# A change to a kernel

A Trainium2 kernel in raw Bass. Each change is traced through the code before it is run; then its result is given, and at the end why.

## The inputs

From the reference program:

~~~python
D_MODEL = 1024
BATCH = 1
SEQ = 512
DEPTH = 2
DEC_BATCH = 8
DEC_SEQ = 1
PAST_LEN = 2048
PAGE_SIZE = 128
N_MIXERS = 2
N_HEADS = 8
QK_NOPE_DIM = 128
QK_ROPE_DIM = 64
QK_HEAD_DIM = QK_NOPE_DIM + QK_ROPE_DIM
V_HEAD_DIM = 128
Q_LORA_RANK = D_MODEL // 2
KV_LORA_RANK = D_MODEL // 4
ROPE_THETA = 10000.0
CONV_WIDTH = 3
D_FF = 2816
EPS = 1e-6
Q_BLOCK = 128
ATTN_SCALE = QK_HEAD_DIM ** -0.5
kernel_name = "hybrid_mla_shortconv_macaron_step"
_drawn_inputs = setup_inputs
def setup_inputs(seed: int = 0) -> dict:
    key = jax.random.key(seed)
    ks = iter(jax.random.split(key, 40))
    f32 = jnp.float32
    def w(shape, fan_in):
        return jax.random.normal(next(ks), shape, f32) * (fan_in ** -0.5)
    def gain(shape):
        return 1.0 + 0.05 * jax.random.normal(next(ks), shape, f32)
    n_pages = PAST_LEN // PAGE_SIZE
    n_used = DEC_BATCH * n_pages
    n_pool = (n_used * 5) // 4
    x_prompt = jax.random.normal(next(ks), (BATCH, SEQ, D_MODEL), f32)
    x_sample = jax.random.normal(next(ks), (DEC_BATCH, DEC_SEQ, D_MODEL), f32)
    cache_latent = jax.random.normal(next(ks), (n_pool, PAGE_SIZE, KV_LORA_RANK), f32)
    cache_krope = jax.random.normal(next(ks), (n_pool, PAGE_SIZE, QK_ROPE_DIM), f32)
    state_conv = jax.random.normal(next(ks), (DEC_BATCH, CONV_WIDTH - 1, D_MODEL), f32)
    page_table = jax.random.permutation(next(ks), n_pool)[:n_used].reshape(DEC_BATCH, n_pages).astype(jnp.int32)
    return {
        "x_prompt": x_prompt, "x_sample": x_sample,
        "cache_latent": cache_latent, "cache_krope": cache_krope, "state_conv": state_conv,
        "page_table": page_table,
        "norm_ffn1": gain((DEPTH, D_MODEL)),
        "w_ffn1_gate": w((DEPTH, D_MODEL, D_FF), D_MODEL),
        "w_ffn1_up": w((DEPTH, D_MODEL, D_FF), D_MODEL),
        "w_ffn1_down": w((DEPTH, D_FF, D_MODEL), D_FF),
        "norm_mix": gain((DEPTH, D_MODEL)),
        "norm_ffn2": gain((DEPTH, D_MODEL)),
        "w_ffn2_gate": w((DEPTH, D_MODEL, D_FF), D_MODEL),
        "w_ffn2_up": w((DEPTH, D_MODEL, D_FF), D_MODEL),
        "w_ffn2_down": w((DEPTH, D_FF, D_MODEL), D_FF),
        "w_dq": w((D_MODEL, Q_LORA_RANK), D_MODEL),
        "q_a_norm": gain((Q_LORA_RANK,)),
        "w_uq": w((Q_LORA_RANK, N_HEADS, QK_HEAD_DIM), Q_LORA_RANK),
        "w_dkv": w((D_MODEL, KV_LORA_RANK + QK_ROPE_DIM), D_MODEL),
        "kv_a_norm": gain((KV_LORA_RANK,)),
        "q_norm": gain((QK_HEAD_DIM,)),
        "k_norm": gain((QK_HEAD_DIM,)),
        "w_uk": w((KV_LORA_RANK, N_HEADS, QK_NOPE_DIM), KV_LORA_RANK),
        "w_uv": w((KV_LORA_RANK, N_HEADS, V_HEAD_DIM), KV_LORA_RANK),
        "w_o_attn": w((N_HEADS, V_HEAD_DIM, D_MODEL), N_HEADS * V_HEAD_DIM),
        "w_conv_in": w((D_MODEL, 3 * D_MODEL), D_MODEL),
        "conv_w": w((CONV_WIDTH, D_MODEL), CONV_WIDTH),
        "w_conv_out": w((D_MODEL, D_MODEL), D_MODEL),
    }
def setup_inputs(seed=0):
    import zlib
    import numpy as np
    out = dict(_drawn_inputs(seed))
    spreads = {}
    factors = {'q_a_norm': 5.504, 'q_norm': 5.68, 'k_norm': 5.401}
    for name, (base, spread) in spreads.items():
        noise = np.random.default_rng([zlib.crc32(name.encode()), seed]).standard_normal(out[name].shape)
        drawn = base * np.exp(spread * noise) if base else spread * noise
        out[name] = __import__('jax').numpy.asarray(drawn.astype(out[name].dtype))
    for name, factor in factors.items():
        out[name] = (out[name] * factor).astype(out[name].dtype)
    return out
~~~

## The kernel

This version passes the check below. Parts that the changes do not touch are left out, as marked.

~~~python
from contextlib import ExitStack
import numpy as np
import concourse.bass as bass
from concourse import mybir
F32 = mybir.dt.float32
F32R = mybir.dt.float32r
I32 = mybir.dt.int32
ALU = mybir.AluOpType
ACT = mybir.ActivationFunctionType
AX = mybir.AxisListType
P = 128
D = 1024
KD = D // P
SEQ = 512
QT = SEQ // P
DEC = 8
T = SEQ + DEC
# ... lines 18 to 20 left out
H = 8
NOPE = 128
ROPE = 64
# ... lines 24 to 39 left out
RAW = 4
UC = 1024
DOWN = (8, 8, NF - 16)
# ... lines 43 to 54 left out
class Unit:
    in_parts = ()
    def __init__(self, base, it=0, step=0):
        assert step % RAW == 0
        self.slot, self.half = base % RAW, base % 2
        self.more = (KQ - 1) * sum(1 for q in Unit.in_parts if q % RAW == self.slot and q <= base)
        self.n = base + step * it
        self.turn = base // RAW + (step // RAW) * it
class Chain:
    def __init__(self, eng, sem):
        self.eng, self.sem, self.n = eng, sem, 0
    def link(self, ins):
        self.n += 1
        ins.then_inc(self.sem, 1)
        self.eng.wait_ge(self.sem, self.n)
def build(nc, a, out, stages=("ffn0", "mla", "ffn1", "ffn2", "conv", "ffn3")):
    ctx = ExitStack()
    with ctx:
        def sb(name, shape, dt=F32, scope=ctx):
            return scope.enter_context(nc.sbuf_tensor(name, shape, dt))
        def sem(name):
# ... lines 76 to 81 stand in the diff
        ident = sb("ident", [P, P])
        ones = sb("ones", [P, P])
        gain = sb("gain", [P, 72])
        acc = sb("acc", [P, T])
        sq = sb("sq", [P, T])
# ... lines 87 to 92 stand in the diff
        latnew = sb("latnew", [DEC, CL + 1])
        mla_rows = cosr[0:KQ + 4].rearrange("p t c -> p (t c)")[:, 0:P]
        st = sb("st", [P, 11, NT])
# ... lines 96 to 98 left out
        with ExitStack() as z:
            h_hi = sb("h_hi", [P, KD * T], F32R, z)
            h_lo = sb("h_lo", [P, KD * T], F32R, z)
        with ExitStack() as z:
            with ExitStack() as y:
                sqb = sb("sqb", [P, 8, T], F32, y)
            with ExitStack() as y:
# ... lines 106 to 109 left out
        with ExitStack() as m:
# ... lines 111 to 120 left out
        with ExitStack() as m:
# ... lines 122 to 134 left out
        with ExitStack() as m:
            wuk_hi = sb("wuk_hi", [P, KC, H * NOPE + 2 * H], F32R, m)
            wuk_lo = sb("wuk_lo", [P, KC, H * NOPE + H], F32R, m)
            with ExitStack() as r:
                q_n = sb("q_n", [P, H, T], F32, r)
                q_r = sb("q_r", [P, H // 2, T], F32, r)
# ... lines 141 to 143 left out
            with ExitStack() as r:
                k_n = sb("k_n", [P, H, SEQ], F32, r)
                k_r = sb("k_r", [P, H // 2, SEQ], F32, r)
# ... lines 147 to 219 left out
        weights_in = [sem(f"weights_in{i}") for i in range(RAW)]
        unit_hi_made, unit_lo_made, unit_used = sem("unit_hi_made"), sem("unit_lo_made"), sem("unit_used")
# ... lines 222 to 235 left out
        kr_made, job_read, turned, k_post_made = (
            sem("kr_made"), sem("job_read"), sem("turned"), sem("k_post_made"))
# ... lines 238 to 243 left out
        scores_made, neg_made, exp_made, pn_made, p_turned = (
            sem("scores_made"), sem("neg_made"), sem("exp_made"), sem("pn_made"), sem("p_turned"))
# ... lines 246 to 266 left out
        stats1_made, q_stats_made, stat_copied, stat_turned, diag_made = (
            sem("stats1_made"), sem("q_stats_made"), sem("stat_copied"), sem("stat_turned"), sem("diag_made"))
# ... lines 269 to 274 stand in the diff
        cache_ones = [sem("cache_ones0"), sem("cache_ones1")]
        state_in, state_T, state_copied = sem("state_in"), sem("state_T"), sem("state_copied")
# ... lines 277 to 287 left out
        CQ, KV, UQ, UK, UV, WO = 0, 4, 8, 14, 16, 18
# ... lines 289 to 301 left out
        def load_unit(sp, un, src, n, shape):
            if not (isinstance(un.n, int) and un.n < RAW):
                sp.wait_ge(unit_lo_made, un.n - RAW + 1)
            dst = raw[:, un.slot, 0:n].rearrange("p (k c) -> p k c", k=shape)
            sp.dma_start(dst, src).then_inc(weights_in[un.slot], 16)
        def split_hi(act, un, n=UC, dst=None):
            act.wait_ge(weights_in[un.slot], 16 * (un.turn + 1 + un.more))
            if not (isinstance(un.n, int) and un.n < 2):
                act.wait_ge(unit_used, un.n - 1)
# ... lines 311 to 313 left out
            nc.scalar.copy(w_hi[:, un.half, 0:n] if dst is None else dst, src).then_inc(unit_hi_made, 1)
        def split_lo(dve, un, n=UC, dst=None):
            dve.wait_ge(unit_hi_made, un.n + 1)
            src = raw[:, un.slot, 0:n]
            if dst is None:
                nc.vector.tensor_tensor(w_lo[:, un.half, 0:n], src, w_hi[:, un.half, 0:n],
                                        ALU.subtract).then_inc(unit_lo_made, 1)
            else:
                src = src.rearrange("p (k c) -> p k c", k=KC)
                nc.vector.tensor_tensor(dst[1], src, dst[0], ALU.subtract).then_inc(unit_lo_made, 1)
# ... lines 324 to 344 left out
        def publish_dve(dve, n, k):
            dve.wait_ge(hh_made, KD * n + k + 1)
            nc.vector.scalar_tensor_tensor(out=cols(h_lo, k * T, T), in0=cols(xT, k * T, T),
                                           scalar=cols(gain, KD * GAIN[n] + k, 1), in1=cols(h_hi, k * T, T),
                                           op0=ALU.mult, op1=ALU.subtract).then_inc(h_ready, 1)
# ... lines 350 to 353 left out
            nc.vector.tensor_tensor(acc[:], acc[:], sq[:], ALU.add).then_inc(acc_done, 1)
# ... lines 355 to 360 left out
        def norm_dve(dve, n):
# ... lines 362 to 366 left out
            nc.vector.tensor_scalar(two(inv[:]), slot(3), 1.0 / D, EPS, ALU.mult, ALU.add).then_inc(ms_made, 1)
# ... lines 368 to 373 left out
        def ffn_sp(sp, i, u0):
# ... lines 375 to 386 left out
            with sp.Fori(0, 2) as it:
                for j in range(12):
                    k0 = sum(DOWN[:j % 3])
                    nk = DOWN[j % 3]
                    load_unit(sp, Unit(u0 + 2 * NF + j, it, 12),
                              dw[:, k0:k0 + nk, bass.ds((4 * it + j // 3) * P, P)], nk * P, nk)
        def ffn_pe(pe, i, u0):
            n, f0 = FFN_NORM[i], NF * FFN_AT[i]
            def gate_up(it):
                first = isinstance(it, int)
                for j in range(4):
# ... lines 398 to 409 left out
                    mm.then_inc(unit_used, 1)
# ... lines 411 to 415 left out
            with pe.Fori(0, 2) as it:
                for j in range(12):
# ... lines 418 to 429 left out
                    mm.then_inc(unit_used, 1)
        def ffn_act(act, i, u0):
            n, f0 = FFN_NORM[i], NF * FFN_AT[i]
            def gate_up(it):
                for j in range(2):
# ... lines 435 to 442 left out
                    nc.scalar.copy(cols(g_hi, (2 * it + j) * T, T), hid_t[:]).then_inc(hid_hi_made, 1)
# ... lines 444 to 459 left out
        def ffn_dve(dve, i, u0):
            n, f0 = FFN_NORM[i], NF * FFN_AT[i]
            def gate_up(it):
                for j in range(2):
# ... lines 464 to 468 left out
                    dve.wait_ge(unit_used, Unit(u0 + 2 * j, it, 4).n + 1)
                    nc.vector.tensor_tensor(two(gate_t[:]), slot(2 * j), two(inv[:]), ALU.mult).then_inc(gate_scaled, 1)
                    split_lo(dve, Unit(u0 + 2 * j + 3, it, 4))
                    dve.wait_ge(unit_used, Unit(u0 + 2 * j + 1, it, 4).n + 1)
# ... lines 473 to 479 left out
                    nc.vector.tensor_tensor(cols(g_lo, (2 * it + j) * T, T), hid_t[:],
                                            cols(g_hi, (2 * it + j) * T, T), ALU.subtract).then_inc(hid_done, 1)
# ... lines 482 to 504 left out
        def add_sp(sp, u0, w, it):
            w = w.rearrange("(k p) d -> p k d", p=P)
            for j in range(4):
                load_unit(sp, Unit(u0 + j, it, 4), w[:, :, bass.ds((4 * it + j) * P, P)], UC, KD)
        def add_pe(pe, u0, n, mh, ml, operand=None):
            with pe.Fori(0, 2) as it:
                for j in range(4):
# ... lines 512 to 518 left out
                    mm.then_inc(unit_used, 1)
        def add_act(act, u0, n, publish=True):
# ... lines 521 to 528 left out
        def add_dve(dve, u0, n, publish=True):
            with dve.Fori(0, 2) as it:
                for j in range(4):
                    split_lo(dve, Unit(u0 + j + 2, it, 4))
                    dve.wait_ge(unit_used, Unit(u0 + j, it, 4).n + 1)
                    xk = two(cols(xT, (4 * it + j) * T, T))
                    nc.vector.tensor_tensor(xk, slot(j), xk, ALU.add).then_inc(x_ready, 1)
# ... lines 536 to 550 left out
        def conv_pe(pe, u0):
# ... lines 552 to 558 left out
            for j in range(3 * KD):
# ... lines 560 to 571 left out
                mm.then_inc(unit_used, 1)
# ... lines 573 to 583 left out
        def conv_act(act, u0):
            n = CONV_NORM
            def finish_tile(m):
                act.wait_ge(u_made, m + 1)
                nc.scalar.copy(tail[:, m, 0:2], ue[:, m % 2, DEC + SEQ:]).then_inc(tail_made, 1)
                nc.scalar.copy(tail[:, m, 2:], ue[:, m % 2, 0:DEC]).then_inc(tail_made, 1)
                act.wait_ge(z_made, m + 1)
                nc.scalar.copy(z_hi[:, m * T:(m + 1) * T], cz[:]).then_inc(zh_made, 1)
# ... lines 592 to 600 left out
            nc.scalar.copy(tail_nat[:, 0:512], ps[0:2 + DEC, 0, :]).then_inc(tails_copied[0], 1)
# ... lines 602 to 605 left out
        def conv_dve(dve, u0, step):
# ... lines 607 to 611 left out
            def finish_tile(m):
                dve.wait_ge(zh_made, m + 1)
                nc.vector.tensor_tensor(z_lo[:, m * T:(m + 1) * T], cz[:], z_hi[:, m * T:(m + 1) * T],
                                        ALU.subtract).then_inc(z_ready, 1)
                dve.wait_ge(z_ready, m + 1)
            for j in range(3 * KD):
# ... lines 618 to 629 left out
                dve.wait_ge(unit_used, u0 + j + 1)
# ... lines 631 to 659 left out
        J_KT = J_V + 2 * QT
        J_END = J_KT + 3 * QT
# ... lines 662 to 667 left out
        def q_wait(eng, u0, t):
            if t % 2 == 0:
                eng.wait_ge(q_even_made, t // 2 + 1)
            else:
                eng.wait_ge(unit_used, u0 + UQ + t // 2 + 1)
        def rows_wait(eng, u0, j):
            if j < J_V:
# ... lines 675 to 677 left out
                else:
                    eng.wait_ge(unit_used, u0 + UK + g + 1)
            else:
# ... lines 681 to 683 left out
                else:
                    eng.wait_ge(unit_used, u0 + UV + g + 1)
        def mla_sp(sp, u0):
# ... lines 687 to 707 left out
            for j in range(6):
                un = Unit(u0 + UQ + j)
                src = uq[:, :, 4 * j:4 * j + 4, NOPE:] if j < 2 else uq[:, :, 2 * j - 4:2 * j - 2, 0:NOPE]
                sp.wait_ge(unit_lo_made, un.n - RAW + 1)
# ... lines 712 to 714 left out
            for g in range(2):
                load_unit(sp, Unit(u0 + UK + g), wuk_src[:, :, g * 512:(g + 1) * 512], UC, KC)
            for g in range(2):
                load_unit(sp, Unit(u0 + UV + g), wuv_src[:, :, g * 512:(g + 1) * 512], UC, KC)
# ... lines 719 to 724 left out
            def sequence(b, s, used=None):
                cache = (cache0, cache1)[s]
                for p in range(PAGES):
# ... lines 728 to 732 left out
                    sp.dma_start(cache[:, p, 0:CL], a["cache_latent"][bass.ds(page, 1)].rearrange("o p c -> p (o c)")
                                 ).then_inc(cache_in[s][p // 4], 16)
# ... lines 735 to 744 stand in the diff
                for s in range(2):
                    sequence(2 * it + s, s, 2 * it + s - 1)
            add_sp(sp, u0 + WO, wo, 1)
        def rows_product(dst, hi, lo, wh, wl, start, stop):
            nc.tensor.matmul(dst, hi, wh, start=start, stop=False)
            nc.tensor.matmul(dst, hi, wl, start=False, stop=False)
            return nc.tensor.matmul(dst, lo, wh, start=False, stop=stop)
# ... lines 752 to 758 left out
        def mla_pe(pe, u0):
            n = MLA_NORM
            pe.wait_ge(x_ready, KD * n + 5)
            for m in range(KQ):
# ... lines 763 to 771 left out
                mm.then_inc(unit_used, 1)
# ... lines 773 to 780 left out
            for u in range(4):
                un = Unit(u0 + KV + u)
                pe.wait_ge(unit_lo_made, un.n + 1)
                for i in range(NT):
# ... lines 785 to 787 left out
                    for kk in range(2):
                        k = 2 * u + kk
                        c0 = k * T + col0(i)
# ... lines 791 to 793 left out
                mm.then_inc(unit_used, 1)
            def q_tile(t):
# ... lines 796 to 810 left out
                mm.then_inc(unit_used if t % 2 else q_even_made, 1)
# ... lines 812 to 855 left out
            def rows_bank(j):
# ... lines 857 to 859 left out
                else:
                    pe.wait_ge(job_read, j - 5)
# ... lines 862 to 864 left out
            for g in range(2):
                pe.wait_ge(unit_lo_made, u0 + UK + g + 1)
                for i in range(NT):
# ... lines 868 to 872 left out
                    mm.then_inc(rows_made if i < QT else unit_used, 1)
# ... lines 874 to 881 left out
            nc.tensor.transpose(ps[0:DEC, ZB, 0:P], accy[:, 0:DEC], ident[:]).then_inc(stat_turned, 1)
# ... lines 883 to 894 left out
            def v_tile(q):
# ... lines 896 to 904 left out
                mm.then_inc(rows_made if i < QT - 1 else unit_used, 1)
# ... lines 906 to 960 left out
        def absorb_dve(dve, step):
            dve.wait_ge(qa_hi_made, KC)
            for c in range(KC):
                o = Z_QA + c * H * DEC
                src = ps[:, ZB, o:o + H * DEC].rearrange("p (h b) -> p h b", h=H)
                ins = nc.vector.tensor_tensor(qa_lo[:, c].rearrange("p b h -> p h b"), src,
                                              qa_hi[:, c].rearrange("p b h -> p h b"), ALU.subtract)
            ins.then_inc(qa_made, 1)
# ... lines 969 to 972 left out
            step.link(nc.vector.tensor_tensor(qr2[0:ROPE, :, H:], qrT[:], qr2[0:ROPE, :, 0:H], ALU.subtract))
            step.link(nc.vector.memset(wuk_hi[:, :, H * NOPE + H:].bitcast(F32), 0.0))
            step.link(nc.vector.tensor_reduce(same_head[:], ident[:].rearrange("p (g r) -> p r g", g=GROUPS)[:, 0:H, :], AX.X,
                                              ALU.add))
        def prompt_pe(pe):
# ... lines 978 to 986 left out
            def turn(s):
# ... lines 988 to 992 left out
                    pe.wait_ge(pt_made, s - 1)
                for j in range(i + 1):
# ... lines 995 to 1016 stand in the diff
                    nk = (i + 1) * P
                    act.wait_ge(neg_made, s + 1)
                    if s >= 2:
# ... lines 1020 to 1025 stand in the diff
                    if e % QT == 0 and e:
                        act.wait_ge(o_made, e // QT)
                    i = e % QT
                    nc.scalar.copy(pt[:, 0:i + 1, i * P:(i + 1) * P],
                                   ps[:, 4 + e % 2, 0:(i + 1) * P].rearrange("p (j q) -> p j q", j=i + 1)).then_inc(pt_made, 1)
                if s >= 7 and (s - 7) % 4 == 0:
                    head_hi(act, (s - 7) // 4)
            head_hi(act, H - 1)
        def head_hi(act, h):
            act.wait_ge(o_made, h + 1)
            nc.scalar.copy(hv_hi[:, h, DEC:], ps[:, 6 + h % 2, :]).then_inc(o_hi_made, 1)
        def head_lo(dve, h):
# ... lines 1038 to 1049 stand in the diff
                if s >= 1:
                    e = s - 1
                    nk = (e % QT + 1) * P
                    dve.wait_ge(exp_made, e + 1)
# ... lines 1054 to 1059 stand in the diff
        SPAN = ((0, 384), (384, 384), (768, 264))
        def decode_pe(pe):
            def turn(s, t, g, it):
# ... lines 1063 to 1069 left out
                for c in range(KC):
                    nc.tensor.transpose(ps[:, o, c * P:(c + 1) * P], cache[:, t, c * P:(c + 1) * P], ident[:])
                if t % 4 == 0:
                    pe.wait_ge(kr_lo_made, 4 * (2 * it + s) + t // 4 + 1)
                nc.tensor.transpose(ps[:, o, CL:CL + P], kr_pair[:, t, :].bitcast(F32), ident[:]).then_inc(t_made, 1)
# ... lines 1075 to 1092 left out
            def pair(it, last):
                first = isinstance(it, int) and it == 0
# ... lines 1095 to 1117 left out
            def keys_at(s, t, g, w, b, prev):
                first = isinstance(g, int) and g < 2
# ... lines 1120 to 1129 left out
                for c in range(KC):
                    th, tl = latT_hi[:, t % 2, c * P:(c + 1) * P], latT_lo[:, t % 2, c * P:(c + 1) * P]
                    for q, (x, wd) in enumerate(((th, wuk_hi), (th, wuk_lo), (tl, wuk_hi))):
                        for e, (c0, nn) in enumerate(SPAN):
                            nn += H if c == 0 and q == 0 and e == 2 else 0
                            mm = nc.tensor.matmul(ps[:, o + e, 0:nn], x, wd[:, c, c0:c0 + nn],
# ... lines 1136 to 1151 left out
            for h in range(H):
                for c in range(KC):
# ... lines 1154 to 1160 stand in the diff
                    act.wait_ge(k_made, g - 1)
                o = 6 + t % 2
                nc.scalar.copy(krT[:, t % 2, :], ps[:, o, CL:CL + P]).then_inc(krt_made, 1)
                nc.scalar.copy(latT_hi[:, t % 2, :], ps[:, o, 0:CL]).then_inc(lath_made, 1)
            def squares(t, g, w):
# ... lines 1166 to 1169 left out
                for e, (c0, nn) in enumerate(SPAN):
                    nn = min(nn, H * NOPE - c0)
                    ins = nc.scalar.activation(ksq[:, t % 2, c0:c0 + nn], ps[:, o + e, 0:nn], ACT.Square)
                ins.then_inc(squares_made, 1)
# ... lines 1174 to 1185 left out
            def kr_hi(s, q, it):
                cache = (cache0, cache1)[s]
                act.wait_ge(cache_in[s][q], 128 * (it + 1))
                nc.scalar.copy(kr_pair[:, 4 * q:4 * q + 4, 0:ROPE], cache[:, 4 * q:4 * q + 4, KR:KR + ROPE]).then_inc(kr_hi_made, 1)
            def pair(it, last):
                first = isinstance(it, int) and it == 0
                for s in range(2):
                    for t in range(PAGES):
# ... lines 1194 to 1197 left out
                            kr_hi(s, t // 4 + 1, it)
                        if t == 14 and not (last and s == 1):
# ... lines 1200 to 1205 stand in the diff
            pair(0, False)
            with act.Fori(1, DEC // 2 - 1) as it:
# ... lines 1208 to 1212 left out
            nc.scalar.copy(hv_hi[:, :, 0:DEC], ps[:, 3, 0:H * DEC].rearrange("p (h b) -> p h b", h=H)).then_inc(os_hi_made, 1)
        def decode_pool(pool):
            pool.wait_ge(mx_made, 1)
            nc.gpsimd.partition_all_reduce(mxa[:], mx8[:], P, bass.bass_isa.ReduceOp.max).then_inc(mxa_made, 1)
            pool.wait_ge(s_new_read, 1)
            with pool.Fori(2, DEC + 1) as count:
# ... lines 1219 to 1225 stand in the diff
            def query(b):
                if not (isinstance(b, int) and b == 0):
# ... lines 1228 to 1234 left out
            def lo(t, g):
                dve.wait_ge(lath_made, g + 1)
                nc.vector.tensor_tensor(latT_lo[:, t % 2, :], ps[:, 6 + t % 2, 0:CL], latT_hi[:, t % 2, :],
                                        ALU.subtract).then_inc(latl_made, 1)
            def sums_of(s, t, g, w):
                o = 3 * (w % 2)
                dve.wait_ge(squares_made, g + 1)
                nc.vector.tensor_reduce(sc[:, s, t, :], ps[:, o + 2, 2 * P:2 * P + 2 * H].rearrange("p (a h) -> p h a", a=2), AX.X,
                                        ALU.add).then_inc(scores_copied, 1)
                nc.vector.tensor_reduce(kss[:, s, t, :], ksq[:, t % 2, :].rearrange("p (h d) -> p h d", h=H), AX.X,
                                        ALU.add).then_inc(kss_made, 1)
            def softmax_part(s, cnt, t, g, o=0):
                if t == 0:
                    dve.wait_ge(krq_made, cnt)
                    nc.vector.tensor_reduce(krs[:], krq[:], AX.X, ALU.add).then_inc(krs_made, 1)
                if t == 1:
                    dve.wait_ge(krs_made, cnt)
                    dve.wait_ge(kss_made, g)
                    nc.vector.tensor_tensor(kms[:], kss[:, s], krs[:].unsqueeze(2).to_broadcast([P, PAGES, H]),
                                            ALU.add).then_inc(kms_made, 1)
                    dve.wait_ge(kms_made, 2 * cnt - 1)
                    nc.vector.tensor_scalar(kms[:], kms[:], 1.0 / HD, EPS, ALU.mult, ALU.add).then_inc(kms_made, 1)
# ... lines 1257 to 1267 left out
                if t == 5:
                    dve.wait_ge(mxa_made, cnt)
                    nc.vector.tensor_tensor(sc[:, s], sc[:, s], mxa[:].unsqueeze(1).to_broadcast([P, PAGES + 1, H]),
                                            ALU.subtract).then_inc(sc_ready, 1)
# ... lines 1272 to 1284 left out
            def pair(it, last):
                first = isinstance(it, int) and it == 0
                for s in range(2):
                    b = 2 * it + s
                    for t in range(PAGES):
                        g = 2 * PAGES * it + PAGES * s + t
                        if not (last and s == 1 and t == PAGES - 1):
                            lo((t + 1) % PAGES, g + 1)
# ... lines 1293 to 1295 left out
                            kr_lo(1 - s, 0, 4 * (b + 1))
                        if not (first and s == 0):
# ... lines 1298 to 1303 stand in the diff
                dve.wait_ge(kr_hi_made, n + 1)
                nc.vector.tensor_tensor(kr_pair[:, 4 * q:4 * q + 4, ROPE:], cache[:, 4 * q:4 * q + 4, KR:KR + ROPE],
                                        kr_pair[:, 4 * q:4 * q + 4, 0:ROPE], ALU.subtract).then_inc(kr_lo_made, 1)
            kr_lo(0, 0, 0)
            lo(0, 0)
# ... lines 1309 to 1316 left out
            nc.vector.tensor_tensor(hv_lo[:, :, 0:DEC], ps[:, 3, 0:H * DEC].rearrange("p (h b) -> p h b", h=H),
                                    hv_hi[:, :, 0:DEC], ALU.subtract).then_inc(os_lo_made, 1)
        def mla_act(act, u0):
            n = MLA_NORM
            hi = lambda u, m_=UC, dst=None: split_hi(act, Unit(u0 + u), m_, dst)
# ... lines 1322 to 1325 left out
            for m in range(KQ):
                hi(m + 2, UC if m < 2 else nkv)
                if m == 0:
                    act.wait_ge(gainq_made, 1)
                act.wait_ge(unit_used, u0 + CQ + m + 1)
# ... lines 1331 to 1345 left out
            act.wait_ge(unit_used, u0 + KV + 4)
# ... lines 1347 to 1352 left out
            for t in range(12):
# ... lines 1354 to 1359 left out
                if t < 4:
                    if t >= 2:
                        act.wait_ge(swapped, t - 1)
                    nc.scalar.copy(two(qrw[:, t % 2, :]), src).then_inc(raw_copied, 1)
# ... lines 1364 to 1368 left out
                if t == 6:
                    act.wait_ge(tv_made, 2)
                    nc.scalar.copy(lt_hi[:, :, 0:DEC], ps[:, XB, 0:KC * DEC].rearrange("p (c q) -> p c q", c=KC)).then_inc(tv_hi_made, 1)
# ... lines 1372 to 1374 left out
            def keys(g, i):
# ... lines 1376 to 1386 left out
                nc.scalar.copy(sq[:, NOPE:NOPE + 1], ps[:, KB[j % 6], 0:1]).then_inc(job_read, 1)
            for i in range(NT):
                keys(0, i)
            hi(16)
            act.wait_ge(q_stats_made, 1)
            nc.scalar.copy(two(accy[:]), ps[:, XB:XB + 2, 0:HALF]).then_inc(stat_copied, 1)
# ... lines 1393 to 1395 left out
            hi(17)
            root(3, rk[:], stat8[:])
            def value(q):
                g, i = q // QT, q % QT
                rows_wait(act, u0, J_V + q)
                nc.scalar.copy(v[:, i, g * 512:(g + 1) * 512], ps[:, KB[(J_V + q) % 6], :]).then_inc(job_read, 1)
            def wuk_rows(r):
                act.wait_ge(wuk_turned, r + 1)
                nc.scalar.copy(wukT[:, 2 * r:2 * r + 2, :].rearrange("p h c -> p (h c)"), ps[:, XB, :]).then_inc(wukT_made, 1)
            act.wait_ge(row_root, 3)
            value(0)
            value(1)
# ... lines 1408 to 1414 stand in the diff
            folded = ps[:, ZB, Z_FOLD:Z_FOLD + H * DEC].rearrange("p (h b) -> p h b", h=H)
            nc.scalar.copy(qr2[:, :, 0:H].rearrange("p b h -> p h b"), folded).then_inc(qr2_hi_made, 1)
            nc.scalar.copy(qrT[:].rearrange("p b h -> p h b"), folded[0:ROPE]).then_inc(qrT_made, 1)
            value(5)
# ... lines 1419 to 1425 stand in the diff
            for c in range(KC):
                o = Z_QA + c * H * DEC
                src = ps[:, ZB, o:o + H * DEC].rearrange("p (h b) -> p h b", h=H)
                nc.scalar.copy(qa_hi[:, c].rearrange("p b h -> p h b"), src).then_inc(qa_hi_made, 1)
            act.wait_ge(rows_out, 16 * 4)
            for i in range(QT):
                for part in range(3):
                    act.wait_ge(turned, 3 * i + part + 1)
# ... lines 1434 to 1441 stand in the diff
        def mla_dve(dve, u0, step):
            n = MLA_NORM
            link = step.link
            def lo(u, m_=UC, dst=None):
                split_lo(dve, Unit(u0 + u), m_, dst)
            nkv = 2 * (CL + ROPE)
            def rec(index, dst, tmp, src, scale):
                link(nc.vector.tensor_scalar(tmp, src, scale, EPS, ALU.mult, ALU.add))
# ... lines 1450 to 1456 left out
            link(nc.vector.tensor_copy(halves(swap)[:, :, 0, :], halves(ident)[:, :, 1, :]))
            link(nc.vector.tensor_copy(halves(swap)[:, :, 1, :], halves(ident)[:, :, 0, :]))
            link(nc.vector.tensor_tensor(fold[:].rearrange("p (a c) -> p a c", a=2),
                                         ident[:, 0:ROPE].unsqueeze(1).to_broadcast([P, 2, ROPE]),
                                         ident[:, ROPE:].unsqueeze(1).to_broadcast([P, 2, ROPE]), ALU.add))
            link(nc.vector.memset(qrp[:], 0.0))
            nc.vector.memset(mq[:], 1.0).then_inc(mla_consts, 1)
            for m in range(KQ):
# ... lines 1465 to 1468 left out
                lo(m + 2, UC if m < 2 else nkv)
# ... lines 1470 to 1472 left out
                nc.vector.scalar_tensor_tensor(out=two(cq_lo[:, c]), in0=slot(m), scalar=gainq[:, m:m + 1], in1=two(cq_hi[:, c]),
                                               op0=ALU.mult, op1=ALU.subtract).then_inc(cq_made, 1)
                if m >= 1:
                    if m >= 2:
                        dve.wait_ge(accy_made, m - 1)
                    nc.vector.tensor_tensor(accy[:], accy[:], sq[:], ALU.add).then_inc(accy_made, 1)
            dve.wait_ge(accy_made, KQ - 1)
            link(nc.vector.tensor_scalar(accy[:], accy[:], HD * EPS / QR, None, ALU.mult))
            nc.vector.scalar_tensor_tensor(out=accy[:], in0=acc[:], scalar=HD * EPS * EPS / D, in1=accy[:],
                                           op0=ALU.mult, op1=ALU.add).then_inc(ext_made, 1)
# ... lines 1483 to 1493 left out
            def q_leave(e):
                dve.wait_ge(sqq_made, e + 1)
                src = slot(QSLOT[e % 3])
                if e < 4:
                    nc.vector.tensor_tensor(two(q_r[:, e, :]), src, two(cosT[:]), ALU.mult).then_inc(q_left, 1)
                else:
                    nc.vector.tensor_scalar(two(q_n[:, e - 4, :]), src, gqc[:, 0:1], None, ALU.mult).then_inc(q_left, 1)
            def q_turn(p):
# ... lines 1502 to 1507 left out
                nc.vector.tensor_tensor(q_r[:, p, :], q_r[:, p, :], rope_t[:], ALU.add).then_inc(qr_made, 1)
# ... lines 1509 to 1537 left out
            nc.vector.tensor_tensor(lt_lo[:, :, DEC:].rearrange("p c (i q) -> p i c q", i=QT),
                                    ps[:, XB:XB + 2, :].rearrange("p b (e c q) -> p (b e) c q", e=2, c=KC),
                                    lt_hi[:, :, DEC:].rearrange("p c (i q) -> p i c q", i=QT), ALU.subtract).then_inc(tv_lo_made, 1)
            q_leave(6)
            dve.wait_ge(tv_hi_made, 2)
            nc.vector.tensor_tensor(lt_lo[:, :, 0:DEC], ps[:, XB, 0:KC * DEC].rearrange("p (c q) -> p c q", c=KC),
                                    lt_hi[:, :, 0:DEC], ALU.subtract).then_inc(tv_lo_made, 1)
# ... lines 1545 to 1558 left out
            def k_keep(g, i):
                j = NT * g + i
                dve.wait_ge(job_read, j + 1)
# ... lines 1562 to 1573 left out
            link(nc.vector.tensor_scalar(order(mq[0:DEC, QT, :]), group(ps[0:DEC, ZB, 0:P]), 1.0 / HD, EPS ** 3,
                                         ALU.mult, ALU.add))
            nc.vector.reciprocal(mqi[:], mq[:]).then_inc(row_rec, 1)
            dve.wait_ge(ksum_made, 8 * NT)
            link(nc.vector.tensor_tensor(stat8[:], rk[:], st[:, krss, :].unsqueeze(2).to_broadcast([P, NT, H]), ALU.add))
            rec(3, stat8[:], stat8[:], stat8[:], 1.0 / HD)
            dve.wait_ge(row_root, 3)
            nc.vector.tensor_tensor(diag[:], qs[0:DEC, QT, :].unsqueeze(2).to_broadcast([DEC, H, DEC]),
                                    ident[0:DEC, 0:DEC].unsqueeze(1).to_broadcast([DEC, H, DEC]), ALU.mult).then_inc(diag_made, 1)
            lo(17)
# ... lines 1584 to 1596 left out
            nc.vector.tensor_tensor(qsT[:], q_n[:, :, 0:DEC], qsb, ALU.mult).then_inc(qsT_made, 1)
            for e in range(2):
                r = slice(e * ROPE, (e + 1) * ROPE)
                pick = lambda w: w.rearrange("p (a e) b -> p a e b", e=2)[:, :, e, :]
                ins = nc.vector.tensor_tensor(pick(qrp[r]), q_r[r, :, 0:DEC], pick(qsb[r]), ALU.mult)
# ... lines 1602 to 1610 stand in the diff
            nc.vector.tensor_tensor(s_new[:], s_new[:], own[:], ALU.add).then_inc(s_new_read, 1)
            nc.vector.memset(cache0[:, :, ONE:ONE + 2], 1.0).then_inc(cache_ones[0], 1)
            prompt_dve(dve, step)
# ... lines 1614 to 1620 stand in the diff
                    a["norm_ffn1"][1], a["norm_mix"][1], a["norm_ffn2"][1]] + [a["conv_w"][j] for j in range(CONV)]
            for t in range(QT):
                sp.dma_start(x_nat[:, t, :], a["x_prompt"][0, t * P:(t + 1) * P, :]).then_inc(x_in, 16)
# ... lines 1624 to 1626 left out
        def start_pool(pool):
            step = Chain(pool, pool_step)
            step.link(nc.gpsimd.memset(ident[:], 0.0))
            nc.gpsimd.affine_select(out=ident[:], in_=ident[:], compare_op=ALU.not_equal, fill=1.0, base=0,
                                    pattern=[[-1, P]], channel_multiplier=1).then_inc(ident_made, 1)
            step.link(nc.gpsimd.memset(ones[:], 1.0))
            step.link(nc.gpsimd.memset(causal[:], 0.0))
            step.link(nc.gpsimd.affine_select(out=causal[:], in_=causal[:], compare_op=ALU.is_ge, fill=NEG, base=0,
# ... lines 1635 to 1639 left out
        def start_pe(pe):
# ... lines 1641 to 1643 left out
            nc.tensor.transpose(ps[:, 7, 0:72], gain_rows[:], ident[0:72, 0:72]).then_inc(gains_T, 1)
            for k in range(KD):
# ... lines 1646 to 1652 left out
                nc.tensor.transpose(ps[:, 2 * s + 1, 0:DEC], xs_nat[:, k * P:(k + 1) * P],
                                    ident[0:DEC, 0:DEC]).then_inc(xt_made, 1)
# ... lines 1655 to 1676 left out
        def end_pe(pe):
            pe.wait_ge(x_ready, final_x())
            for t in range(NT):
                c0, w = col0(t), width(t)
# ... lines 1681 to 1688 left out
        def end_copy(eng, copy, half):
            for t in range(NT):
# ... lines 1691 to 1694 left out
                copy(y_nat[0:w, t % 2, half * 512:(half + 1) * 512], ps[0:w, 2 * (t % 4) + half, :]).then_inc(y_copied[half], 1)
# ... lines 1696 to 1709 left out
        def _(sp):
# ... lines 1711 to 1720 left out
        def _(pool):
# ... lines 1722 to 1725 left out
        def _(pe):
# ... lines 1727 to 1736 left out
        def _(act):
# ... lines 1738 to 1747 left out
        def _(dve):
# ... lines 1749 to 1795 left out
~~~

## The check

Each version is built for the chip and then run in the instruction-level simulator with its race detector on. The run must end, and the outputs must be finite and agree with the reference within bounds. A version can fail by a data race, a semaphore race, a deadlock, NaN or inf, wrong values, a read of memory that it has not written, or a refusal by the build. The simulator fills memory that was never written with NaN and refuses most reads of bytes that still belong to an earlier tile. The race detector takes semaphore waits and drains, with what follows from them, as order. Queue order serves between TensorE's matmuls and transposes, except in the row-tile case below; on another engine it does not order a compute instruction's write after an earlier compute instruction's read, whatever the distance. It also counts as data races, when nothing orders them, two engines on one PSUM bank and 32-partition quadrant, reads included; two matmuls from different row tiles of one tiling mode into one bank and quadrant; and two Pool instructions in which different Q7 cores both read or both write the same 16 partitions, the cores being counted from each operand's start partition. A wait on an engine's compute instruction covers its earlier compute instructions. Most reads of SBUF or PSUM bytes last written under another tensor's name are refused, padding included.

## Change 1, to the kernel above

~~~diff
--- before.py
+++ after.py
@@ -76,6 +76,8 @@
             return ctx.enter_context(nc.semaphore(name))
         ps = ctx.enter_context(nc.psum_tensor("ps", [P, 8, 512], F32))
         xT = sb("xT", [P, KD * T])
+        with ExitStack() as z:
+            rope_hl = sb("rope_hl", [P, RAW, UC], F32R, z)
         raw = sb("raw", [P, RAW, UC])
         w_hi = sb("w_hi", [P, 2, UC], F32R)
         w_lo = sb("w_lo", [P, 2, UC], F32R)
@@ -87,6 +89,9 @@
         inv = sb("inv", [P, T])
         causal = sb("causal", [P, P])
         own = sb("own", [DEC, DEC, H])
+        with ExitStack() as z:
+            ident_r = sb("ident_r", [P, P], F32R, z)
+            causal_r = sb("causal_r", [P, P], F32R, z)
         cosr = sb("cosr", [P, NT, RH])
         sinr = sb("sinr", [P, NT, RH])
         kr = inv[:, HD:HD + NT * ROPE].rearrange("p (t c) -> p t c", t=NT)
@@ -269,6 +274,7 @@
         qsb_made, qsT_made, qrp_made, qr_folded, qrT_made = (
             sem("qsb_made"), sem("qsT_made"), sem("qrp_made"), sem("qr_folded"), sem("qrT_made"))
         rows_made, k_copied = sem("rows_made"), sem("k_copied")
+        split_hi_made, split_done, masks_made = sem("split_hi_made"), sem("split_done"), sem("masks_made")
         os_hi_made, os_lo_made = (
             sem("os_hi_made"), sem("os_lo_made"))
         cache_in = [[sem(f"cache{i}_in{g}") for g in range(PAGES // 4)] for i in range(2)]
@@ -735,10 +741,10 @@
                     sp.dma_start(cache[:, p, KR:], a["cache_krope"][bass.ds(page, 1)].rearrange("o p c -> p (o c)")
                                  ).then_inc(cache_in[s][p // 4], 16)
             wo = a["w_o_attn"].rearrange("h v d -> (h v) d")
-            add_sp(sp, u0 + WO, wo, 0)
             sp.wait_ge(s_new_read, 1)
             sequence(0, 0)
             sp.wait_ge(attn_left, 1)
+            add_sp(sp, u0 + WO, wo, 0)
             sequence(1, 1)
             sp.dma_start(wuv_raw[:], wuv_src).then_inc(wuv_in, 16)
             with sp.Fori(1, DEC // 2) as it:
@@ -995,22 +1001,63 @@
                     mm = nc.tensor.transpose(ps[:, 4 + s % 2, j * P:(j + 1) * P], pn[:, s % 2, j * P:(j + 1) * P], ident[:])
                 mm.then_inc(p_turned, 1)
             pe.wait_ge(job_read, J_END)
+            pe.wait_ge(masks_made, 2)
             for s in range(QT * H + 3):
                 if s < QT * H:
                     h, i = s // QT, s % QT
-                    c0 = DEC + i * P
-                    r = ROPE * (h % 2)
+                    qh, ql, kh, kl = head_parts(h)
+                    qrh, qrl, krh, krl = rope_parts(h)
+                    c = slice(i * P, (i + 1) * P)
                     nk = (i + 1) * P
+                    if i == 0:
+                        pe.wait_ge(split_done, h + 1)
                     if s >= 4:
                         pe.wait_ge(exp_made, s - 3)
-                    nc.tensor.matmul(ps[:, i, 0:nk], q_n[:, h, c0:c0 + P], k_n[:, h, 0:nk], start=True, stop=False)
-                    nc.tensor.matmul(ps[:, i, 0:nk], q_r[r:r + ROPE, h // 2, c0:c0 + P], k_r[r:r + ROPE, h // 2, 0:nk],
-                                     start=False, stop=True).then_inc(scores_made, 1)
+                    o = ps[:, i, 0:nk]
+                    nc.tensor.matmul(o, qh[:, c], kh[:, 0:nk], start=True, stop=False)
+                    nc.tensor.matmul(o, qh[:, c], kl[:, 0:nk], start=False, stop=False)
+                    nc.tensor.matmul(o, ql[:, c], kh[:, 0:nk], start=False, stop=False)
+                    nc.tensor.matmul(ps[:, i, i * P:nk], ident_r[:], causal_r[:], start=False, stop=False)
+                    nc.tensor.matmul(o, qrh[:, c], krh[:, 0:nk], start=False, stop=False)
+                    nc.tensor.matmul(o, qrh[:, c], krl[:, 0:nk], start=False, stop=False)
+                    nc.tensor.matmul(o, qrl[:, c], krh[:, 0:nk], start=False, stop=True).then_inc(scores_made, 1)
                 if s >= 6 and (s - 6) % 4 == 0:
                     values((s - 6) // 4)
                 if 2 <= s < QT * H + 2:
                     turn(s - 2)
-        def prompt_act(act):
+        def head_parts(h):
+            return (w_hi[:, h % 2, 0:SEQ], w_lo[:, h % 2, 0:SEQ], w_hi[:, h % 2, SEQ:], w_lo[:, h % 2, SEQ:])
+        def pair_parts(p):
+            q, k = rope_hl[:, p % 2, :], rope_hl[:, 2 + p % 2, :]
+            return q[:, 0:SEQ], q[:, SEQ:], k[:, 0:SEQ], k[:, SEQ:]
+        def rope_parts(h):
+            r = ROPE * (h % 2)
+            return [w[r:r + ROPE] for w in pair_parts(h // 2)]
+        def head_split_act(act, h):
+            qh, _, kh, _ = head_parts(h)
+            if h >= 2:
+                act.wait_ge(scores_made, QT * (h - 1))
+            nc.scalar.copy(qh, q_n[:, h, DEC:]).then_inc(split_hi_made, 1)
+            nc.scalar.copy(kh, k_n[:, h, :]).then_inc(split_hi_made, 1)
+            if h % 2 == 0:
+                qrh, _, krh, _ = pair_parts(h // 2)
+                nc.scalar.copy(qrh, q_r[:, h // 2, DEC:]).then_inc(split_hi_made, 1)
+                nc.scalar.copy(krh, k_r[:, h // 2, :]).then_inc(split_hi_made, 1)
+        def head_split_dve(dve, h):
+            qh, ql, kh, kl = head_parts(h)
+            dve.wait_ge(split_hi_made, 6 * (h // 2) + (4 if h % 2 == 0 else 6))
+            nc.vector.tensor_tensor(ql, q_n[:, h, DEC:], qh, ALU.subtract)
+            ins = nc.vector.tensor_tensor(kl, k_n[:, h, :], kh, ALU.subtract)
+            if h % 2 == 0:
+                qrh, qrl, krh, krl = pair_parts(h // 2)
+                nc.vector.tensor_tensor(qrl, q_r[:, h // 2, DEC:], qrh, ALU.subtract)
+                ins = nc.vector.tensor_tensor(krl, k_r[:, h // 2, :], krh, ALU.subtract)
+            ins.then_inc(split_done, 1)
+        def prompt_act(act, u0):
+            nc.scalar.copy(ident_r[:], ident[:]).then_inc(masks_made, 1)
+            nc.scalar.copy(causal_r[:], causal[:]).then_inc(masks_made, 1)
+            act.wait_ge(unit_used, u0 + WO)
+            head_split_act(act, 0)
             for s in range(QT * H + 3):
                 if s < QT * H:
                     h, i = s // QT, s % QT
@@ -1020,6 +1067,8 @@
                         act.wait_ge(p_turned, s - 1)
                     nc.scalar.activation(pn[:, s % 2, 0:nk], ps[:, i, 0:nk], ACT.Exp, bias=nb[:, s:s + 1],
                                          scale=qs[:, i, h:h + 1], accum_out=sums[:, s:s + 1]).then_inc(exp_made, 1)
+                    if i == 0 and h + 1 < H:
+                        head_split_act(act, h + 1)
                 if 2 <= s < QT * H + 2:
                     e = s - 2
                     act.wait_ge(p_turned, e + 1)
@@ -1038,12 +1087,12 @@
             dve.wait_ge(o_hi_made, h + 1)
             nc.vector.tensor_tensor(hv_lo[:, h, DEC:], ps[:, 6 + h % 2, :], hv_hi[:, h, DEC:], ALU.subtract).then_inc(o_lo_made, 1)
         def prompt_dve(dve, step):
+            head_split_dve(dve, 0)
             for s in range(QT * H + 1):
                 if s < QT * H:
                     h, i = s // QT, s % QT
                     nk = (i + 1) * P
                     dve.wait_ge(scores_made, s + 1)
-                    step.link(nc.vector.tensor_tensor(ps[:, i, i * P:nk], ps[:, i, i * P:nk], causal[:], ALU.add))
                     step.link(nc.vector.tensor_reduce(mxp[:, s:s + 1], ps[:, i, 0:nk], AX.X, ALU.max))
                     nc.vector.scalar_tensor_tensor(out=nb[:, s:s + 1], in0=mxp[:, s:s + 1], scalar=-1.0,
                                                    in1=qs[:, i, h:h + 1], op0=ALU.mult, op1=ALU.mult).then_inc(neg_made, 1)
@@ -1054,6 +1103,8 @@
                     step.link(nc.vector.reciprocal(rs[:, e:e + 1], sums[:, e:e + 1]))
                     nc.vector.tensor_scalar(pn[:, e % 2, 0:nk], pn[:, e % 2, 0:nk], rs[:, e:e + 1], None,
                                             ALU.mult).then_inc(pn_made, 1)
+                if s % QT == 1 and s // QT + 1 < H:
+                    head_split_dve(dve, s // QT + 1)
                 if s >= 8 and s % 4 == 0:
                     head_lo(dve, s // 4 - 2)
             head_lo(dve, H - 1)
@@ -1154,7 +1205,7 @@
                     mm = nc.tensor.matmul(ps[:, 3, h * DEC:(h + 1) * DEC], wuv_raw[:, c, h * VD:(h + 1) * VD], oT[:, c, h, :],
                                           start=(c == 0), stop=(c == KC - 1))
             mm.then_inc(os_made, 1)
-        def decode_act(act):
+        def decode_act(act, hi):
             def latT(t, g):
                 act.wait_ge(t_made, g + 1)
                 if not (isinstance(g, int) and g < 2):
@@ -1200,6 +1251,8 @@
                             kr_hi(1 - s, 0, it + s)
                         if not (first and s == 0):
                             softmax_part(1 - s, 2 * it + s, t)
+                        if first and s == 1 and t in (4, 9):
+                            hi(t // 5)
                         squares(t, g, (PAGES + 1) * s + t + (t >= PAGES // 2))
             kr_hi(0, 0, 0)
             latT(0, 0)
@@ -1219,7 +1272,7 @@
                 pool.wait_ge(s_new_read, 1)
                 pool.wait_ge(mx_made, count)
                 nc.gpsimd.partition_all_reduce(mxa[:], mx8[:], P, bass.bass_isa.ReduceOp.max).then_inc(mxa_made, 1)
-        def decode_dve(dve, step):
+        def decode_dve(dve, step, unit_lo):
             step.link(nc.vector.memset(sc[:, :, PAGES, :], NEG))
             step.link(nc.vector.memset(pr[:], 0.0))
             nc.vector.memset(cache1[:, :, ONE:ONE + 2], 1.0).then_inc(cache_ones[1], 1)
@@ -1298,6 +1351,8 @@
                             softmax_part(1 - s, b, t, g, 3 * (((PAGES + 1) * s + PAGES // 2) % 2))
                         if t == PAGES - 1 and not (last and s == 1):
                             query(b + 1)
+                        if first and s == 1 and t in (4, 9):
+                            unit_lo(t // 5)
                         sums_of(s, t, g, (PAGES + 1) * s + t + (t >= PAGES // 2))
             def kr_lo(s, q, n):
                 cache = (cache0, cache1)[s]
@@ -1408,7 +1463,6 @@
             wuk_rows(0)
             value(2)
             value(3)
-            hi(18)
             wuk_rows(1)
             value(4)
             act.wait_ge(qr_folded, 1)
@@ -1419,7 +1473,6 @@
             wuk_rows(2)
             value(6)
             value(7)
-            hi(19)
             wuk_rows(3)
             act.wait_ge(qa_heads, 1)
             nc.scalar.copy(kr_newT[:], ps[0:ROPE, ZB, Z_KR:Z_KR + DEC]).then_inc(kr_newT_made, 1)
@@ -1434,8 +1487,8 @@
                     dst = k_n[:, 4 * part:4 * part + 4, i * P:(i + 1) * P] if part < 2 else k_r[:, :, i * P:(i + 1) * P]
                     nc.scalar.copy(dst, ps[:, KB[(J_KT + 3 * i + part) % 6], :].rearrange("p (e q) -> p e q", e=4)
                                    ).then_inc(job_read, 1)
-            prompt_act(act)
-            decode_act(act)
+            prompt_act(act, u0)
+            decode_act(act, lambda u: hi(WO + u))
             add_act(act, u0 + WO, n + 1, publish=False)
         def wuk_part(w, g):
             return w[:, :, g * 512:(g + 1) * 512]
@@ -1602,9 +1655,7 @@
             ins.then_inc(qrp_made, 1)
             for i in range(1, QT):
                 k_scale(i)
-            lo(18)
             absorb_dve(dve, step)
-            lo(19)
             dve.wait_ge(s_new_raw, 1)
             step.link(nc.vector.tensor_tensor(s_new[:], ps[0:DEC, ZB, Z_NEW:Z_NEW + H * DEC].rearrange("p (b h) -> p b h", b=DEC),
                                               rk[0:DEC, QT, :].unsqueeze(1).to_broadcast([DEC, DEC, H]), ALU.mult))
@@ -1614,7 +1665,7 @@
             dve.wait_ge(o_lo_made, H)
             nc.vector.memset(rden[:], 0.0).then_inc(attn_left, 1)
             dve.wait_ge(attn_left, 1)
-            decode_dve(dve, step)
+            decode_dve(dve, step, lambda u: lo(WO + u))
             add_dve(dve, u0 + WO, n + 1, publish=False)
         def start_sp(sp):
             rows = [a["norm_ffn1"][0], a["norm_mix"][0], a["norm_ffn2"][0],
~~~

### Trace

1. Hunks in order.
- Allocation: `rope_hl` [128,4,1024] F32R opens and closes before `raw`. `ident_r` and `causal_r` do the same before `cosr`/`sinr`.
- Three semaphores: `split_hi_made`, `split_done`, `masks_made`.
- `mla_sp`: `add_sp(..., 0)` moves after `attn_left`.
- `prompt_pe`: six F32R products plus a mask product in bank `i`; new waits on `masks_made` and `split_done`.
- Split helpers write `w_hi`, `w_lo` and `rope_hl`.
- `prompt_act`: masks, a `unit_used` wait, and splits at `i == 0`.
- `prompt_dve`: the causal add goes; splits run at `s % 4 == 1`.
- Decode: `hi`/`unit_lo` of units 18 and 19 at s=1, t=4 and 9.
- `mla_act`/`mla_dve`: `hi(18)`, `hi(19)`, `lo(18)`, `lo(19)` removed.

2. Space and aliasing. `rope_hl` takes 16384 bytes per partition, the same as `raw`, at the same place. `ident_r` plus `causal_r` take 1024 bytes. `cosr` is 5 × 32 × 4 = 640 bytes if RH is 32 (half of ROPE), and with `sinr` 1280. There is no growth. Each aliased name is written by ACT/DVE before PE reads it. The unprinted readers of `cosr`/`sinr` cannot be checked.

3. Does a weight DMA hit `rope_hl`? Units 18 to 21 load only after `sp.wait_ge(attn_left, 1)`, which follows `dve.wait_ge(o_lo_made, H)`, so after every score. In the other direction, `act.wait_ge(unit_used, u0 + WO)` means units 0 to 17 are consumed. PE consumed them after `unit_lo_made`, which follows `unit_hi_made`, which follows `weights_in`. Both directions of the `raw` reuse are ordered.

4. `w_hi`/`w_lo` reuse. Head h uses half h % 2. For h=2, ACT waits `scores_made >= 4`, head 0 finished. For h=7, it waits 24, heads 0 to 5 finished. Rope slot p % 2 for h=4 was read by heads 0 and 1; the wait is 12, heads 0 to 2. DVE reads of the old halves come before `split_done`, hence before those scores. No overwrite is early.

5. Counts. ACT increments `split_hi_made` 4, 2, 4, 2: totals 4, 6, 10, 12. The formula gives h=0: 4, h=1: 6, h=2: 10, h=7: 24. These agree. `split_done` rises once per head, and PE wants h+1 at `i == 0`. Each semaphore has one incrementing engine.

6. Deadlock? PE at s=4 wants `split_done >= 2`. DVE gives it in iteration 1, after `scores_made 2` and `exp_made 1`, and after ACT's split of head 1 following exp 0. At s=28 it wants 8: DVE iteration 25, ACT after exp 24, whose wait `scores_made >= 24` is already met. PE reaches s=27 without that split. The final head adds none, by `h + 1 < H`. The added waits resemble the existing `exp_made, s - 3`, so no cycle forms.

7. Unit flow in decode. `load_unit` for 21 needs `unit_lo_made >= u0+18`, met by units 0 to 17. ACT's `hi(0)` at s=1, t=4 needs only the DMA and `unit_used >= u0+17`. `lo` follows `unit_hi_made`. `t // 5` gives 0 and 1. `add_sp(..., 1)` starts with unit 22 and needs `unit_lo_made >= u0+19`, supplied in decode. The pipeline closes.

8. Removed waits. `lo(18)`/`lo(19)` gave DVE cover of ACT up to just before `wuk_rows(3)`. `absorb_dve` waits `qa_hi_made, KC`, a later ACT point. On ACT, `hi(18)` waited `unit_used >= u0+17`, which `value(3)` already waits for through `rows_wait`; the printed branch for the last value of the second group gives `u0+18`. Nothing is lost.

9. PSUM and values. The first product has `start=True` over `0:nk`, and the mask covers `i*P:nk` inside it, so its bits are set. `ident_r.T @ causal_r` adds causal once. The K=64 products of one head sit in one row tile (r=0 or 64); the next head in that bank waits `exp_made, s - 3`. DVE now only reads bank i between `scores_made` and `neg_made`, and ACT's Exp follows `neg_made`. Three-term splitting keeps precision as elsewhere. The value of NEG is not printed.

10. Who writes the bytes the ACT splits read? `q_n`/`q_r` come from DVE far earlier. `k_n` and `k_r` come from ACT itself: `nc.scalar.copy(dst, ...).then_inc(job_read, 1)` for i = 0..3, part = 0..2. Before, their reader was PE, behind `pe.wait_ge(job_read, J_END)`. Now `nc.scalar.copy(kh, k_n[:, h, :])` and `nc.scalar.copy(krh, k_r[:, h // 2, :])` read them on ACT. Does ACT wait on those completions?

11. Cover available: ACT's last `turned` wait is 12. PE's job J_KT+11 waited `job_read, j - 5` = J_KT+6, so jobs up to J_KT+5 are complete. Jobs J_KT+6 to J_KT+11 (i=2 and i=3) are not covered. `unit_used >= u0+18` comes from the V products, earlier still. `masks_made` is waited by PE, not ACT. Head 0's `kh` reads columns 256:512 of `k_n[:, 0]`, written by J_KT+6 and J_KT+9. `krh` reads `k_r` columns 256:512, written by J_KT+8 and J_KT+11. Neither has a semaphore or drain between.

12. Does ACT's queue close it? Issue order is FIFO, but the Trainium skill (VectorE: DVE Perf Modes) says a same-engine read after write with no semaphore can be stale, names a ScalarE case, and reports that one intervening DVE op removed it. Here five ACT instructions separate J_KT+11 from `krh`, so stale silicon data is unlikely. The check counts waits and drains as order, though, and queue order only for TensorE. The kernel self-waits at a distance too: `dve.wait_ge(krs_made, cnt)` one trip after the write, and `link(memset(qrp))` long before its reuse. The pair stays unordered.

13. Later heads: for h >= 2, `scores_made` follows PE's `job_read J_END`, which covers all k writes. For h=1, exp 0 already waited `neg_made 1`, from scores. DVE's reads follow `split_hi_made`; these lie later on ACT than the writes, and a wait covers earlier instructions. Only head 0's ACT split is exposed.

14. Weighing. Aliases, counts, weight pipeline and mask product all close. The one open access is head 0's ACT read of `k_n`/`k_r` just after ACT's own writes, present on every schedule. Forecast: a data race report there. The doubt is whether the detector accepts a distant write-then-read on one in-order engine.

Verdict before the run: it fails with a data race (chance of passing: 34 in 100).

### Result

The version failed with a data race.

~~~text
RaceCondition: Single-core race (core 0)
READ(k_n) without proper synchronization with prior op WRITE(k_n) which is Activation instruction #278, but this READ is only synchronized with Activation instructions through #277.
Prior Instruction I-13646 : ACT TensorCopy wait:S[turned]>=7 out=[dt.float32@k_n_set+256:[[4096, 128], [512, 4], [1, 128]]] in=[dt.float32@ps_set+3072:[[4096, 128], [1, 512]]]  update:S[job_read]++1
Current Instruction I-13661 : ACT TensorCopy out=[dt.float32r@w_hi_set+512:[[2048, 128], [1, 512]]] in=[dt.float32@k_n_set:[[4096, 128], [1, 512]]]  update:S[split_hi_made]++1
  Fil
~~~

## Trying a fix

Steps 10 and 11 found it. Instruction #278, waiting `turned` >= 7, is job J_KT+6 (i=2, part=0) writing `k_n`; I-13661 is head 0's `kh` copy, covered only through #277. The repair must wait for J_END in `prompt_act`, which also covers the `krh` read.

~~~diff
--- before.py
+++ after.py
@@ -1058,4 +1058,5 @@
             nc.scalar.copy(causal_r[:], causal[:]).then_inc(masks_made, 1)
             act.wait_ge(unit_used, u0 + WO)
+            act.wait_ge(job_read, J_END)
             head_split_act(act, 0)
             for s in range(QT * H + 3):
~~~

`job_read` at J_END counts all twelve k copies, so both `k_n` and `k_r` are complete before head 0 is split. All those copies are issued before the wait and PE already waits for the same count, so no cycle or new count arises. The remaining risk is a second fault behind this one, such as ACT's new read of `causal`, written by Pool behind left-out waits, or an unprinted reader of `cosr`. Chance of passing: 73 in 100.

The patched version passed the check.

The run confirms that one wait ends the reported race and that no second fault showed behind it; `causal` and the `cosr`/`sinr` readers, named as risks, raised no report. The patch cures the fault. It gives up ACT starting head 0's split while its last transposed copies still complete, and keeps the whole change. The same wait at the top of `prompt_act` would also serve, and so would a drain there, so "must wait for J_END" above is too strict. The patched version was not run on a chip.

## Why change 1 failed

The deciding rule is the message's and the check's: outside TensorE, a read needs to be ordered after a prior write by semaphore waits or a drain, directly or through another engine, even when the same engine made that write. Before the change PE read `k_n` and `k_r`, behind `pe.wait_ge(job_read, J_END)`.

Chip harm is unclear. The Trainium skill (VectorE: DVE Perf Modes) measured stale same-engine reads between consecutive instructions, and one intervening DVE op removed them. Here five ACT copies follow the last `k_n` write for head 0 before the read.

The trace in hindsight. Steps 10 and 11 decided it, and they hold. The result settles step 12's doubt: ACT queue order at that distance is not accepted for a read after a write. That step's five instructions between J_KT+11 and `krh` are five copies, the `unit_used` wait not counted. Step 2 took RH as 32 and left the readers of `cosr`/`sinr` open; the patched version's pass closes that for the check. The `krh` read of `k_r` has the same gap, though no run showed it alone; the patched version orders it by the same wait.

To carry over. When a change makes an engine read a buffer that it writes itself, where another engine read it before behind a wait, check that the read is ordered after this engine's own last writes, by a wait or drain on this engine or by waits that pass through another; a wait on a producer that lags by a ring of PSUM banks proves only the older ones.
